# A change to a kernel

A Trainium2 kernel in raw Bass for eight cores. Each change is traced through the code before it is run; then its result is given, and at the end why.

## The inputs

From the reference program:

~~~python
D_MODEL = 1024
BATCH = 2
SEQ = 8192
DEPTH = 1
CHUNK = 64
MIX_WIDTH = D_MODEL
A_WIDTH = MIX_WIDTH // 2
B_WIDTH = MIX_WIDTH - A_WIDTH
GMLP_BLOCK = 128
A_HEADS = 4
A_HEAD_DIM = A_WIDTH // A_HEADS
CONV_WIDTH = 31
FFN_HIDDEN = ((8 * D_MODEL + 3 * 256 - 1) // (3 * 256)) * 256
IN_WIDTH = 2 * A_WIDTH + 2 * B_WIDTH
RMS_EPS = 1e-6
LN_EPS = 1e-5
def setup_inputs(seed: int = 0) -> dict:
    key = jax.random.key(seed)
    ks = jax.random.split(key, 20)
    f32 = jnp.float32
    d = D_MODEL
    inp = {}
    inp['x'] = jax.random.normal(ks[0], (BATCH, SEQ, d), f32)
    inp['norm1_g'] = 1.0 + 0.05 * jax.random.normal(ks[1], (d,), f32)
    inp['w_in'] = jax.random.normal(ks[2], (d, IN_WIDTH), f32) * d ** -0.5
    inp['gmlp_ln_g'] = 1.0 + 0.05 * jax.random.normal(ks[3], (A_WIDTH,), f32)
    inp['gmlp_ln_b'] = 0.02 * jax.random.normal(ks[4], (A_WIDTH,), f32)
    inp['gmlp_w_s'] = jax.random.normal(ks[5], (A_HEADS, GMLP_BLOCK, GMLP_BLOCK), f32) * GMLP_BLOCK ** -0.5
    inp['gmlp_b_s'] = 1.0 + 0.1 * jax.random.normal(ks[6], (A_HEADS, GMLP_BLOCK), f32)
    inp['conv_w'] = jax.random.normal(ks[7], (CONV_WIDTH, B_WIDTH), f32) * CONV_WIDTH ** -0.5
    inp['conv_b'] = 0.02 * jax.random.normal(ks[8], (B_WIDTH,), f32)
    inp['conv_ln_g'] = 1.0 + 0.05 * jax.random.normal(ks[9], (B_WIDTH,), f32)
    inp['conv_ln_b'] = 0.02 * jax.random.normal(ks[10], (B_WIDTH,), f32)
    inp['w_out'] = jax.random.normal(ks[11], (MIX_WIDTH, d), f32) * MIX_WIDTH ** -0.5
    inp['norm2_g'] = 1.0 + 0.05 * jax.random.normal(ks[12], (d,), f32)
    inp['w_gate'] = jax.random.normal(ks[13], (d, FFN_HIDDEN), f32) * d ** -0.5
    inp['w_up'] = jax.random.normal(ks[14], (d, FFN_HIDDEN), f32) * d ** -0.5
    inp['w_down'] = jax.random.normal(ks[15], (FFN_HIDDEN, d), f32) * FFN_HIDDEN ** -0.5
    inp['final_norm_g'] = 1.0 + 0.05 * jax.random.normal(ks[16], (d,), f32)
    return inp
~~~

## The kernel

This version passes the check below. Parts that the changes do not touch are left out, as marked.

~~~python
import numpy as np
from contextlib import ExitStack
import concourse.bass as bass
import concourse.mybir as mybir
from concourse.bass_utils import run_bass_kernel_spmd
F32 = mybir.dt.float32
BF16 = mybir.dt.bfloat16
AF = mybir.ActivationFunctionType
ALU = mybir.AluOpType
NCORES = 8
D = 1024
TOK = 2048
NT = TOK // 128
# ... lines 14 to 26 left out
HALO = 32
CW = 31
QUADS = 8
HSC = 540
RMS_EPS = 1e-6
LN_EPS = 1e-5
# ... lines 33 to 44 stand in the diff
def build_program():
    nc = bass.Bass("TRN2", target_bir_lowering=False)
    def din(name, shape, dt=F32):
        return nc.dram_tensor(name, list(shape), dt, kind="ExternalInput").ap()
    x_d = din("x", [TOK, D])
    xh_d = din("xh", [HALO, D])
    win_d = din("w_in", [128, 4 * 4096])
    wout_d = din("w_out", [8, 128, D])
    wg_d = din("w_gate", [128, FH * 8])
    wu_d = din("w_up", [128, FH * 8])
    wd_d = din("w_down", [128, FH // 128 * D])
# ... lines 56 to 58 left out
    wst_d = din("wst", [128, 512])
# ... lines 60 to 67 left out
    with ExitStack() as stack:
# ... lines 69 to 85 left out
        def sb(shape, dt):
            return place(region(int(np.prod(shape[1:])) * (4 if dt == F32 else 2)), shape, dt)
        def bank(i, n=512):
            return psall[:, i * 512:i * 512 + n]
        def bank16(i):
            return bank(i).bitcast(BF16)
        xres = sb([128, NT, D], F32)
        o_slot = [region(8192) for _ in range(2)]
        xsT = [place(o, [128, 8, 512], BF16) for o in o_slot]
# ... lines 95 to 101 stand in the diff
        hs = sb([128, 16, HSC], BF16)
        o_cw = region(8192)
        cw = place(o_cw, [128, 16 * QUADS, 32], BF16)
        cpk = sb([128, C_END], F32)
# ... lines 106 to 108 left out
        grow = sb([128, D], F32)
        stats = sb([128, 256], F32)
        o_xs = region(4096)
        xs = [place(o_xs + 2048 * i, [128, D], BF16) for i in range(2)]
        o_v = region(8192)
        vb = [place(o_v + 2048 * i, [128, 512], F32) for i in range(2)]
# ... lines 115 to 117 left out
        tmp = place(o_u + 4096, [128, 512], F32)
# ... lines 119 to 127 left out
        wstf = tmp.rearrange("p (h i) -> p h i", h=4)
        bsb = uT[0].rearrange("p (h i) -> p h i", h=4)
        ones = uT[1][:, 0:128]
        g1row = place(o_out, [128, D], F32)
        bsrow = place(o_out + 4096, [128, 512], F32)
        sigh = place(o_out + 8192, [128, 128], F32)
# ... lines 134 to 142 left out
        g3row = place(o_xs, [128, D], F32)
        ot = [place(o_out + 4096 * i, [128, D], F32) for i in range(4)]
        identf = cpk[:, C_ID:C_ID + 128]
        ss1, ss2, ss3 = stats[:, 0:17], stats[:, 17:33], stats[:, 33:49]
        r1, r2, r3 = stats[:, 49:66], stats[:, 66:82], stats[:, 82:98]
        mvv, mvc = stats[:, 98:130], stats[:, 130:162]
        rv, rc = stats[:, 162:178], stats[:, 178:194]
        bnv = [stats[:, 194 + 6 * i:200 + 6 * i] for i in range(2)]
        bnc = [stats[:, 206 + 6 * i:212 + 6 * i] for i in range(2)]
        eps = [stats[:, 218 + i:219 + i] for i in range(2)]
# ... lines 153 to 158 stand in the diff
        def dma_T(n):
            return s[f"d_T{n % 2}"], 16 * ((n - HALO_N - 1) // 2 + 1)
        def glu_of(g, k):
            return 4 * g + k
        def staging(m):
            if m in (2, 3):
                return hst2[m - 2], s[f"d_hst{m}"], 16
            return hst[m % 2], s[f"d_hst{m % 2}"], 16 * ((m - 4) // 2 + 2 if m >= 4 else 1)
        def load_count(p):
# ... lines 168 to 173 stand in the diff
        ZU_BANKS = [2, 3, 2, 3]
        F_BANKS = [4, 6, 4, 6]
        F3_BANKS = [0, 6, 0, 6]
        PG_BANKS, PU_BANKS = [2, 3], [4, 5]
        PD_BANKS = [6, 0]
        def sync_program(sp):
            def load_x_first(t):
                sp.dma_start(out=xres[:, t, :], in_=x_v[:, t, :]).then_inc(s[f"d_x{t}"], 16)
            sp.dma_start(out=g1row[0:1, :], in_=rows_d[0:1, 0:D]).then_inc(s["d_g1"], 16)
            load_x_first(0)
            sp.dma_start(out=cpk[:], in_=cpk_d).then_inc(s["d_cpk"], 16)
            load_x_first(1)
            sp.dma_start(out=bsrow[0:1, :], in_=bsb_d[0:1, :]).then_inc(s["d_bs"], 16)
# ... lines 187 to 193 stand in the diff
                m = glu_of(g, k)
                lo = HALO + 512 * g
                sp.wait_ge(s["v_glu"], m + 1)
                buf, done, _ = staging(m)
                sp.dma_start(out=h_d[128 * k:128 * k + 128, lo:lo + 512], in_=buf).then_inc(done, 16)
            def load_hs(g, hf):
                for k in (2 * hf, 2 * hf + 1):
                    _, done, value = staging(glu_of(g, k))
                    sp.wait_ge(done, value)
                if g == 0:
                    sp.wait_ge(s["d_hsth"], 16)
                else:
                    sp.wait_ge(s["p_cv"], 4 * (g - 1) + 2 * hf + 2)
                for sh in range(4):
                    lo = 512 * g + HALO - 28 - sh
                    sp.dma_start(out=hs[32 * sh:32 * sh + 32, 8 * hf:8 * hf + 8, :],
                                 in_=h_v[:, 8 * hf:8 * hf + 8, lo:lo + HSC]).then_inc(s[f"d_hs{hf}"], 16)
            def transpose_tile(n):
                sp.wait_ge(s["v_xs"], n + 1)
                if n <= NT:
                    g, j = (n - 1) // 4, (n - 1) % 4
                    out = xsT[g % 2]
                    if g >= 2:
                        sp.wait_ge(s["p_E1"], 4 * (g - 1))
                else:
                    g, j = (n - 1 - NT) // 4, (n - 1) % 4
                    out = hnT[g]
                    if g != 1:
                        sp.wait_ge(s["p_E1"], {0: 12, 2: 16, 3: 16}[g])
                    else:
# ... lines 224 to 238 stand in the diff
            transpose_tile(tile_of(6))
            transpose_tile(tile_of(7))
            load_hs(0, 0)
            load_hs(0, 1)
            for g in range(1, NG):
                if g == NG - 1:
                    sp.wait_ge(s["v_xs"], NT + 1)
                    sp.dma_start(out=grow[:], in_=rows_d[:, D:2 * D]).then_inc(s["d_g2"], 16)
                store_h(g, 0)
# ... lines 248 to 251 left out
                if g < NG - 1:
                    for k in range(4):
                        sp.wait_ge(s["a_sq1"], tile_of(4 * g + k) + 1)
# ... lines 255 to 278 left out
        def pool_program(gp):
            n_eps = [0]
            def rsqrt(out, var, e, done, npart=128):
# ... lines 282 to 285 left out
                gp.wait_ge(s["g_eps"], n_eps[0])
                gp.tensor_tensor(out=out, in0=eps[i][0:npart, :], in1=half[0:npart, :], op=ALU.pow).then_inc(s[done], 1)
            def x_rsqrt(n):
                npart = HALO if n == HALO_N else 128
                gp.wait_ge(s["a_sq1"], n + 1)
                rsqrt(r1[0:npart, n:n + 1], ss1[0:npart, n:n + 1], RMS_EPS, "g_r1", npart)
            def v_rsqrt(t):
                gp.wait_ge(s["v_vst"], t + 1)
                rsqrt(rv[:, t:t + 1], mvv[:, 2 * t + 1:2 * t + 2], LN_EPS, "g_rv")
            def c_rsqrt(t):
                gp.wait_ge(s["v_cst"], t + 1)
                rsqrt(rc[:, t:t + 1], mvc[:, 2 * t + 1:2 * t + 2], LN_EPS, "g_rc")
                gp.wait_ge(s["g_rc"], t + 1)
                gp.tensor_scalar(out=nc_[:, t:t + 1], in0=mvc[:, 2 * t:2 * t + 1], scalar1=rc[:, t:t + 1], scalar2=-1.0,
                                 op0=ALU.mult, op1=ALU.mult).then_inc(s["g_nc"], 1)
            def h_rsqrt(t):
                gp.wait_ge(s["a_sq2"], t + 1)
                rsqrt(r2[:, t:t + 1], ss2[:, t:t + 1], RMS_EPS, "g_r2")
# ... lines 304 to 318 stand in the diff
                    gp.wait_ge(s["p_gu"], 2 * NG * OFFS[p - 1])
                parts = ((0, HEAD, f"d_wa_{b}"), (HEAD, n, f"d_wb_{b}"))
                if p == 0:
                    parts = (parts[0], (HEAD, HEAD + 1, "d_wm"), (HEAD + 1, n, "d_wb_0"))
                for lo, hi, done in parts:
                    if p == 0 and lo == HEAD:
                        gp.wait_ge(s["d_hs1"], 64 * NG)
                    lo, hi = 1024 * lo, 1024 * hi
                    gp.dma_start(out=wgb[b][:, lo:hi], in_=wg_d[:, f0 + lo:f0 + hi]).then_inc(s[done], 16)
                    gp.dma_start(out=wub[b][:, lo:hi], in_=wu_d[:, f0 + lo:f0 + hi]).then_inc(s[done], 16)
            def load_down(p):
                b, n, f0 = p % 2, PORTIONS[p], OFFS[p] * 1024
# ... lines 331 to 352 stand in the diff
                if i == 1:
                    for hf in range(2):
                        gp.wait_ge(s[f"d_hs{hf}"], 64)
                    gp.dma_start(out=wout, in_=wout_d.rearrange("c p n -> p c n")).then_inc(s["d_wout"], 16)
# ... lines 357 to 362 left out
                else:
                    gp.wait_ge(s["p_zu"], 4 * NG)
# ... lines 365 to 370 left out
            gp.wait_ge(*dma_T(1 + NT + 9))
# ... lines 372 to 374 left out
            for n in range(2 * NT - 1, 2 * NT + 1):
                gp.wait_ge(*dma_T(n))
            for p in range(1, NP):
                load_gate_up(p)
# ... lines 379 to 385 stand in the diff
                for b in banks:
                    if b in held:
                        pe.wait_ge(*held[b])
            def transposes(n, b, npart=128):
                wait_bank(b)
                pe.wait_ge(s["v_xs"], n + 1)
                for dc in range(8):
                    ins = pe.transpose(out=bank16(b)[:, dc * 128:dc * 128 + npart],
                                       in_=xs[n % 2][0:npart, dc * 128:(dc + 1) * 128],
                                       identity=identb[0:npart, 0:npart])
                ins.then_inc(s["p_T"], 1)
# ... lines 397 to 420 stand in the diff
            def z_v(g, j):
                t, b = 4 * g + j, ZV_BANKS[j]
# ... lines 423 to 429 stand in the diff
            def spatial(g, h):
                b = SP_BANKS[h]
                wait_bank(b)
                pe.wait_ge(s["v_wst"], 2)
                for j in range(4):
                    pe.wait_ge(s["v_vn"], 4 * g + j + 1)
                    ins = pe.matmul(bank(b)[:, 128 * j:128 * j + 128], lhsT=vn[j][:, 128 * h:128 * h + 128],
                                    rhs=wsT[:, h, :], start=True, stop=True)
                ins.then_inc(s["p_sp"], 1)
                held[b] = (s["v_tmp"], 4 * g + h + 1)
            def z_u(g, h):
                b = ZU_BANKS[h]
# ... lines 442 to 448 stand in the diff
            def conv(g, k):
                b = k % 2
                wait_bank(b)
                pe.wait_ge(s["v_cw"], 1)
                pe.wait_ge(s[f"d_hs{k // 2}"], 64 * (g + 1))
                for q in range(QUADS):
                    for j in range(4):
                        ins = pe.matmul(bank(b)[32 * j:32 * j + 32, :], lhsT=cw[:, (4 * k + j) * QUADS + q, :],
                                        rhs=hs[:, 4 * k + j, 28 - 4 * q:28 - 4 * q + 512],
                                        start=(q == 0), stop=(q == QUADS - 1), tile_position=(0, 32 * j))
                ins.then_inc(s["p_cv"], 1)
                held[b] = (s["a_cT"], 4 * g + k + 1)
            def stage_E1(g):
                for ks in (range(3), range(3, 4)):
                    pe.wait_ge(s["a_cT"], 4 * g + ks[-1] + 1)
                    for j in range(4):
# ... lines 465 to 467 left out
                        for k in ks:
                            ins = pe.transpose(out=bank(b)[:, 128 * k:128 * k + 128],
# ... lines 470 to 473 left out
            def stage_E2(g):
                wait_bank(*E2_BANKS)
                for j in range(4):
                    pe.wait_ge(s["a_cn"], 4 * g + j + 1)
                    for k in range(4):
                        b, lo = E2_BANKS[k], 512 * (k % 2)
                        ins = pe.transpose(out=bank16(b)[:, lo + 128 * j:lo + 128 * j + 128],
# ... lines 481 to 484 left out
            def stage_F(g, j):
# ... lines 486 to 489 left out
                for hf in range(2):
                    for ec in (4, 5, 6, 7, 0, 1, 2, 3):
# ... lines 492 to 494 left out
                        ins = pe.matmul(bank(b + hf), lhsT=side[:, 128 * j:128 * j + 128],
# ... lines 496 to 498 left out
            def gate_up(ui, c):
# ... lines 500 to 508 left out
                for wt, bk, done in ((wgb[b], PG_BANKS[m % 2], "a_sl"), (wub[b], PU_BANKS[m % 2], "v_act")):
                    wait_bank(bk)
                    for dc in range(8):
                        ins = pe.matmul(bank(bk), lhsT=wt[:, 1024 * c + 128 * dc:1024 * c + 128 * dc + 128], rhs=hnT[g][:, dc, :],
# ... lines 513 to 515 left out
            def down(ui, j):
# ... lines 517 to 521 left out
                for hf in range(2):
                    for c in range(n):
                        ins = pe.matmul(bank(bk + hf), lhsT=actT[ui % 2][:, c, 128 * j:128 * j + 128],
# ... lines 525 to 527 left out
            def down_last(j):
                bk = PD_BANKS[j % 2]
                wait_bank(bk, bk + 1)
                for hf in range(2):
                    for i, (ui, c) in enumerate(LAST):
                        p = UNITS[ui][0]
                        if j == 0 and hf == 0:
                            pe.wait_ge(s[f"d_wd_{p % 2}"], 16 * load_count(p))
                            pe.wait_ge(s["v_act"], CHUNKS[ui] + c + 1)
                        ins = pe.matmul(bank(bk + hf), lhsT=actT[ui % 2][:, c, 128 * j:128 * j + 128],
                                        rhs=wdb[p % 2][:, 1024 * c + 512 * hf:1024 * c + 512 * hf + 512],
                                        start=(i == 0), stop=(i == len(LAST) - 1))
                    if j == 3 and hf == 0:
                        ins.then_inc(s["p_lh"], 1)
                ins.then_inc(s["p_dn"], 1)
                held[bk] = held[bk + 1] = (s["v_acc"], 4 * (NU - 2) + j + 1)
            pe.wait_ge(s["v_ones"], 1)
            pe.wait_ge(s["d_g1"], 16)
            for hf in range(2):
# ... lines 547 to 595 stand in the diff
                    for k in range(4):
                        conv(g, k)
                    stage_E1(g)
                    z_b(i, 1)
                    z_b(i, 2)
                    stage_E2(g)
                    z_b(i, 3)
# ... lines 603 to 631 left out
        def scalar_program(act):
# ... lines 633 to 639 left out
            def x_square(t):
                act.wait_ge(s[f"d_x{t % 4}"], 16 * (t // 4 + 1))
                n = tile_of(t)
                square(xres[:, t, :], 128, ss1[:, n:n + 1], "a_sq1", n + 1)
# ... lines 644 to 646 left out
            def y_square(t):
                if t < NT - 1:
                    act.wait_ge(s["v_acc"], FINAL + t + 1)
                    square(xres[:, t, :], 128, ss3[:, t:t + 1], "a_sq3", t + 1)
                else:
                    act.wait_ge(s["v_lh"], 1)
                    square(xres[:, t, 0:512], 128, ss3[:, t:t + 1], "a_sq3", t + 1)
                    act.wait_ge(s["v_acc"], FINAL + t + 1)
                    square(xres[:, t, 512:1024], 128, ss3h, "a_lh", 1)
            def evacuate(n, b, npart=128):
# ... lines 657 to 659 left out
                else:
                    out = xsT[0][:, :, 128 * n:128 * n + 128]
                act.copy(out=out, in_=bank16(b).rearrange("p (c t) -> p c t", c=8)[:, :, 0:npart]).then_inc(s["a_T"], 1)
            def gelu_v(t):
                act.wait_ge(s["p_zv"], t + 1)
                if t >= 2:
# ... lines 666 to 672 stand in the diff
                    act.wait_ge(s["v_ya"], 4 * g + h - 1)
                else:
                    act.wait_ge(s["v_bias"], 1)
                act.activation(out=uT[h % 2], in_=bank(ZU_BANKS[h]), func=AF.Gelu_apprx_tanh).then_inc(s["a_gu"], 1)
            def tanh(m, b):
                act.wait_ge(s["p_zb"], 2 * m + 1)
                if m >= 2:
                    act.wait_ge(s["v_glu"], m - 1)
                act.activation(out=sig[m % 2], in_=bank(b), func=AF.Tanh, scale=0.5).then_inc(s["a_th"], 1)
            def evacuate_conv(g, k):
                act.wait_ge(s["p_cv"], 4 * g + k + 1)
                act.activation(out=cT[g % 2][:, k, :], in_=bank(k % 2), func=AF.Identity,
                               bias=cpk[:, C_CB + k:C_CB + k + 1], scale=1.0).then_inc(s["a_cT"], 1)
            def c_normal(t):
# ... lines 687 to 694 left out
                act.activation(out=cn[j], in_=bank(E1_BANKS[j]), func=AF.Identity, scale=rc[:, t:t + 1],
                               bias=nc_[:, t:t + 1]).then_inc(s["a_cn"], 1)
            def silu_conv(g, k):
                lo = 512 * (k % 2)
# ... lines 699 to 701 left out
                act.activation(out=yTb[:, k, :], in_=bank16(E2_BANKS[k])[:, lo:lo + 512], func=AF.Silu,
                               scale=cpk[:, C_LG + k:C_LG + k + 1], bias=cpk[:, C_LB + k:C_LB + k + 1]).then_inc(s["a_si"], 1)
            def silu(ui, c):
                m = CHUNKS[ui] + c
                act.wait_ge(s["p_gu"], 2 * m + 1)
                if m >= 2:
                    act.wait_ge(s["v_act"], m - 1)
                act.activation(out=sl[m % 2], in_=bank(PG_BANKS[m % 2]), func=AF.Silu).then_inc(s["a_sl"], 1)
            act.wait_ge(s["v_ones"], 1)
# ... lines 711 to 718 stand in the diff
            evacuate(1, 1)
            x_square(3)
            evacuate(2, 0)
# ... lines 722 to 742 stand in the diff
                        evacuate_conv(g, k)
                    c_normal(4 * g)
                    tanh(glu_of(i, 1), ZB_BANKS[1][0])
# ... lines 746 to 748 left out
                    tanh(glu_of(i, 2), ZB_BANKS[2][0])
                    for k in range(4):
                        silu_conv(g, k)
# ... lines 752 to 757 stand in the diff
                    for j in range(4):
                        h_square(4 * g + j)
            g = NG - 1
# ... lines 761 to 776 left out
            for ui in range(2, NU):
                for c in range(PORTIONS[UNITS[ui][0]]):
                    silu(ui, c)
# ... lines 780 to 788 stand in the diff
            act.dma_start(out=y_v[:, NT - 1, 512:1024], in_=ot[3][:, 512:1024]).then_inc(s["d_yh"], 16)
        def vector_program(dve):
            small = [0]
            def step(ins):
                small[0] += 1
                ins.then_inc(s["v_small"], 1)
            def after_small():
                dve.wait_ge(s["v_small"], small[0])
            def scale_xs(n, src, rr, npart=128, row=grow):
                if n - 2 > HALO_N:
                    dve.wait_ge(*dma_T(n - 2))
                elif n >= 2:
                    dve.wait_ge(s["p_T"], n - 1)
                dve.scalar_tensor_tensor(out=xs[n % 2][0:npart, :], in0=src, scalar=rr, in1=row[0:npart, :], op0=ALU.mult,
                                         op1=ALU.mult).then_inc(s["v_xs"], 1)
# ... lines 804 to 810 stand in the diff
                scale_xs(1 + NT + t, xres[:, t, :], r2[:, t:t + 1])
            def glu(m, b):
                dve.wait_ge(s["a_th"], m + 1)
                dve.wait_ge(s["p_zb"], 2 * m + 2)
                if m >= 4:
                    _, done, value = staging(m)
                    dve.wait_ge(done, value - 16)
                dve.scalar_tensor_tensor(out=staging(m)[0], in0=sig[m % 2], scalar=1.0, in1=bank(b), op0=ALU.add,
                                         op1=ALU.mult).then_inc(s["v_glu"], 1)
            def v_stats(t):
                dve.wait_ge(s["a_gv"], t + 1)
# ... lines 822 to 856 left out
                dve.tensor_tensor(out=xres[:, t, :], in0=xres[:, t, :], in1=bank(b, 1024), op=ALU.add).then_inc(s["v_res"], 1)
            def multiply(ui, c):
# ... lines 859 to 863 left out
                dve.tensor_tensor(out=actT[ui % 2][:, c, :], in0=sl[m % 2], in1=bank(PU_BANKS[m % 2]),
                                  op=ALU.mult).then_inc(s["v_act"], 1)
            def accumulate(ui, j):
                t = 4 * UNITS[ui][1] + j
                dve.wait_ge(s["p_dn"], 4 * ui + j + 1)
                dve.tensor_tensor(out=xres[:, t, :], in0=xres[:, t, :], in1=bank(PD_BANKS[j % 2], 1024),
                                  op=ALU.add).then_inc(s["v_acc"], 1)
            def accumulate_last(j):
                t, bk = NT - 4 + j, PD_BANKS[j % 2]
                if j == 3:
                    dve.wait_ge(s["p_lh"], 1)
                    dve.tensor_tensor(out=xres[:, t, 0:512], in0=xres[:, t, 0:512], in1=bank(bk), op=ALU.add).then_inc(
                        s["v_lh"], 1)
                    dve.wait_ge(s["p_dn"], 4 * (NU - 2) + j + 1)
                    dve.tensor_tensor(out=xres[:, t, 512:1024], in0=xres[:, t, 512:1024], in1=bank(bk + 1),
                                      op=ALU.add).then_inc(s["v_acc"], 1)
                else:
                    dve.wait_ge(s["p_dn"], 4 * (NU - 2) + j + 1)
                    dve.tensor_tensor(out=xres[:, t, :], in0=xres[:, t, :], in1=bank(bk, 1024), op=ALU.add).then_inc(
                        s["v_acc"], 1)
# ... lines 884 to 896 stand in the diff
            def output(t):
                dve.wait_ge(s["g_r3"], t + 1)
                if t == 0:
                    dve.wait_ge(s["d_g3"], 16)
                if t >= 4:
                    dve.wait_ge(s[f"d_y{t % 4}"], 16 * (t // 4))
                dve.scalar_tensor_tensor(out=ot[t % 4], in0=xres[:, t, :], scalar=r3[:, t:t + 1], in1=g3row[:],
                                         op0=ALU.mult, op1=ALU.mult).then_inc(s["v_out"], 1)
            dve.memset(ones, 1.0).then_inc(s["v_ones"], 1)
            dve.wait_ge(s["d_cpk"], 16)
# ... lines 907 to 919 stand in the diff
                v_stats(4 * i + 1)
# ... lines 921 to 942 stand in the diff
                    for h in range(4):
                        ins = dve.scalar_tensor_tensor(out=biasT[:, h, :], in0=bank(7)[:, 128 * h:128 * h + 128],
                                                       scalar=cpk[:, C_LNB + h:C_LNB + h + 1], in1=bsb[:, h, :],
                                                       op0=ALU.mult, op1=ALU.add)
# ... lines 947 to 953 stand in the diff
                    glu(glu_of(i, 0), ZB_BANKS[0][1])
                    for j in range(4):
                        c_stats(4 * g + j)
                    glu(glu_of(i, 1), ZB_BANKS[1][1])
                    if i + 1 == NG:
                        hn_tile(1)
                    glu(glu_of(i, 2), ZB_BANKS[2][1])
                    if i + 1 == NG:
                        hn_tile(2)
# ... lines 963 to 980 stand in the diff
                            xs_tile(4 * (i + 1) + j)
                        elif j < 2 and i + 1 == NG:
# ... lines 983 to 1034 left out
def kernel(x, norm1_g, w_in, gmlp_ln_g, gmlp_ln_b, gmlp_w_s, gmlp_b_s, conv_w, conv_b,
# ... lines 1036 to 1038 left out
    B, SEQ, _ = x.shape
    xf = x.reshape(B * SEQ, D)
    cores_per_batch = NCORES // B
    def row(v):
# ... lines 1043 to 1049 left out
    cpk = np.zeros((128, C_END), np.float32)
    cpk[:, C_LG:C_LG + 4] = cols(conv_ln_g)
    cpk[:, C_LB:C_LB + 4] = cols(conv_ln_b)
    cpk[:, C_CB:C_CB + 4] = cols(conv_b)
    cpk[:, C_GT:C_GT + 4] = cols(gmlp_ln_g)
    cpk[:, C_LNB:C_LNB + 4] = cols(gmlp_ln_b)
    cpk[:, C_CWQ:C_CWQ + 16 * QUADS] = cwq
    cpk[:, C_ID:C_ID + 128] = np.eye(128, dtype=np.float32)
    cpk[:, C_ID32:C_ID32 + 32] = np.tile(np.eye(32, dtype=np.float32), (4, 1))
    wst = np.ascontiguousarray(f(gmlp_w_s).transpose(2, 0, 1).reshape(128, 512))
    bsb = np.ascontiguousarray(row(gmlp_b_s))
    def by_rows(w, width):
# ... lines 1062 to 1070 stand in the diff
    for c in range(NCORES):
        r0 = c * TOK
        if c % cores_per_batch == 0:
            xh = np.zeros((HALO, D), np.float32)
        else:
            xh = np.ascontiguousarray(xf[r0 - HALO:r0])
        m = dict(shared)
        m["x"] = np.ascontiguousarray(xf[r0:r0 + TOK])
# ... lines 1079 to 1084 left out
~~~

## The check

Each version is built for the chip and then run in the instruction-level simulator with its race detector on. The run must end, and the outputs must be finite and agree with the reference within bounds. A version can fail by a data race, a semaphore race, a deadlock, NaN or inf, wrong values, a read of memory that it has not written, or a refusal by the build. The simulator fills memory that was never written with NaN and refuses most reads of bytes that still belong to an earlier tile.

## Change 1, to the kernel above

~~~diff
--- before.py
+++ after.py
@@ -33,12 +33,12 @@
 C_LG, C_LB, C_CB, C_GT, C_LNB, C_CWQ, C_ID, C_ID32 = 0, 4, 8, 12, 16, 20, 148, 276
 C_END = 308
 SEMS = (
-    "d_cpk", "d_g1", "d_xh", "d_x0", "d_x1", "d_x2", "d_x3", "d_wb0", "d_wb1", "d_wv0", "d_wv1", "d_wu", "d_wst", "d_bs", "d_wout",
+    "d_cpk", "d_g1", "d_xh", "d_x0", "d_x1", "d_x2", "d_x3", "d_wb0", "d_wb1", "d_wb2", "d_wb3", "d_wv0", "d_wv1", "d_wu", "d_wst", "d_bs", "d_wout",
     "d_g2", "d_g3", "d_wa_0", "d_wa_1", "d_wb_0", "d_wb_1", "d_wm", "d_wd_0", "d_wd_1", "d_hsth", "d_hst0", "d_hst1", "d_hst2", "d_hst3", "d_hs0", "d_hs1",
     "d_T0", "d_T1", "d_y0", "d_y1", "d_y2", "d_y3", "d_yh",
-    "a_warm", "a_bs", "a_sq1", "a_T", "a_gv", "a_gu", "a_th", "a_thh", "a_cT", "a_cn", "a_si", "a_sq2", "a_sl", "a_sq3", "a_lh", "a_oh",
+    "a_warm", "a_bs", "a_sq1", "a_T", "a_gv", "a_gu", "a_th", "a_thh", "a_cT", "a_cn", "a_si", "a_sq2", "a_sl", "a_sq3", "a_lh", "a_std", "a_oh",
     "v_small", "v_grow", "v_cw", "v_wst", "v_ones", "v_bias", "v_xs", "v_glu", "v_gluh", "v_vst", "v_vn", "v_tmp", "v_ya", "v_cst",
-    "v_res", "v_act", "v_acc", "v_lh", "v_og", "v_out",
+    "v_res", "v_act", "v_acc", "v_lh", "v_eps", "v_r3", "v_og", "v_out",
     "p_T", "p_g", "p_bs", "p_rs", "p_zh", "p_zb", "p_zv", "p_sp", "p_zu", "p_cv", "p_E1", "p_E2", "p_F", "p_gu", "p_dn", "p_lh",
     "g_half", "g_eps", "g_r1", "g_rv", "g_rc", "g_nc", "g_r2", "g_r3",
 )
@@ -95,7 +95,9 @@
         cT = [place(o, [128, 4, 512], F32) for o in o_slot]
         o_win = region(32768)
         win_f = place(o_win, [128, 4 * 4096], BF16)
-        win = win_f.rearrange("p (q c n) -> p q c n", q=4, c=8)
+        win_b = win_f[:, 0:8192].rearrange("p (k c n) -> p k c n", k=4, c=8)
+        win_v = win_f[:, 8192:12288].rearrange("p (c n) -> p c n", c=8)
+        win_u = win_f[:, 12288:16384].rearrange("p (c n) -> p c n", c=8)
         o_wout = region(16384)
         wout_f = place(o_wout, [128, 8 * D], BF16)
         wout = wout_f.rearrange("p (c n) -> p c n", c=8)
@@ -153,6 +155,8 @@
         nc_ = stats[:, 224:240]
         half = stats[:, 220:221]
         ss3h = stats[:, 221:222]
+        ss3e = stats[:, 222:223]
+        std = stats[:, 223:224]
         HALO_N = 4
         def tile_of(t):
             return t if t < 4 else t + 1
@@ -168,6 +172,7 @@
             return p // 2 + 1
         ZB_BANKS = [(2, 3), (4, 5), (2, 3), (4, 5)]
         ZV_BANKS = [2, 3, 4, 5]
+        ZV0_BANKS = [6, 7, 0, 1]
         E1_BANKS = [6, 7, 0, 1]
         E2_BANKS = [6, 6, 7, 7]
         SP_BANKS = [0, 1, 0, 1]
@@ -187,7 +192,6 @@
             load_x_first(2)
             load_x_first(3)
             sp.dma_start(out=xh[0:HALO, :], in_=xh_d).then_inc(s["d_xh"], 16)
-            sp.dma_start(out=wstf[:], in_=wst_d.rearrange("p (h i) -> p h i", h=4)).then_inc(s["d_wst"], 16)
             def load_x(t):
                 sp.dma_start(out=xres[:, t, :], in_=x_v[:, t, :]).then_inc(s[f"d_x{t % 4}"], 16)
             def store_h(g, k):
@@ -224,15 +228,17 @@
                         sp.wait_ge(s["p_sp"], 16)
                 sp.dma_start_transpose(out=out[:, :, 128 * j:128 * j + 128], in_=xs[n % 2]).then_inc(s[f"d_T{n % 2}"], 16)
             sp.wait_ge(s["d_wb0"], 16)
+            sp.dma_start(out=wstf[:], in_=wst_d.rearrange("p (h i) -> p h i", h=4)).then_inc(s["d_wst"], 16)
+            store_h(0, 0)
+            store_h(0, 1)
+            sp.wait_ge(s["d_wb3"], 16)
             sp.wait_ge(s["a_sq1"], 4)
             for k in range(4):
                 load_x(4 + k)
-            store_h(0, 0)
-            store_h(0, 1)
+            store_h(0, 2)
             sp.wait_ge(s["v_gluh"], 1)
             sp.dma_start(out=h_d[:, 0:HALO].rearrange("(k c) t -> c k t", c=128),
                          in_=hsth.rearrange("p (k t) -> p k t", k=4)).then_inc(s["d_hsth"], 16)
-            store_h(0, 2)
             transpose_tile(tile_of(4))
             store_h(0, 3)
             transpose_tile(tile_of(5))
@@ -304,15 +310,6 @@
             def y_rsqrt(t):
                 gp.wait_ge(s["a_sq3"], t + 1)
                 rsqrt(r3[:, t:t + 1], ss3[:, t:t + 1], RMS_EPS, "g_r3")
-            def y_rsqrt_last():
-                gp.wait_ge(s["a_sq3"], NT)
-                gp.wait_ge(s["a_lh"], 1)
-                i = n_eps[0] % 2
-                gp.tensor_scalar(out=eps[i], in0=ss3[:, NT - 1:NT], scalar1=ss3h, scalar2=RMS_EPS, op0=ALU.add,
-                                 op1=ALU.add).then_inc(s["g_eps"], 1)
-                n_eps[0] += 1
-                gp.wait_ge(s["g_eps"], n_eps[0])
-                gp.tensor_tensor(out=r3[:, NT - 1:NT], in0=eps[i], in1=half, op=ALU.pow).then_inc(s["g_r3"], 1)
             def load_gate_up(p):
                 b, n, f0 = p % 2, PORTIONS[p], OFFS[p] * 1024
                 if p >= 2:
@@ -331,22 +328,23 @@
                 if p >= 2:
                     gp.wait_ge(s["p_dn"], 4 * NG * (p - 1))
                 gp.dma_start(out=wdb[b][:, 0:1024 * n], in_=wd_d[:, f0:f0 + 1024 * n]).then_inc(s[f"d_wd_{b}"], 16)
-            def load_win(q, lo, hi, done):
-                lo, hi = 4096 * q + lo, 4096 * q + hi
+            def load_win(lo, hi, done):
                 gp.dma_start(out=win_f[:, lo:hi], in_=win_d[:, lo:hi]).then_inc(s[done], 16)
             gp.memset(half, -0.5).then_inc(s["g_half"], 1)
             gp.wait_ge(s["g_half"], 1)
-            gp.wait_ge(s["d_x0"], 16)
-            load_win(0, 0, 2048, "d_wv0")
             x_rsqrt(0)
-            load_win(0, 2048, 4096, "d_wv1")
+            gp.wait_ge(s["d_x1"], 16)
+            load_win(0, 2048, "d_wb0")
             x_rsqrt(1)
-            load_win(1, 0, 4096, "d_wb0")
+            load_win(2048, 4096, "d_wb1")
             x_rsqrt(2)
-            load_win(2, 0, 4096, "d_wb1")
+            load_win(8192, 10240, "d_wv0")
             x_rsqrt(3)
-            load_win(3, 0, 4096, "d_wu")
+            load_win(10240, 12288, "d_wv1")
             x_rsqrt(4)
+            load_win(4096, 6144, "d_wb2")
+            load_win(6144, 8192, "d_wb3")
+            load_win(12288, 16384, "d_wu")
             for i in range(NG):
                 for j in range(4):
                     v_rsqrt(4 * i + j)
@@ -379,7 +377,6 @@
                 load_down(p)
             for t in range(NT - 1):
                 y_rsqrt(t)
-            y_rsqrt_last()
         def tensor_program(pe):
             held = {}
             def wait_bank(*banks):
@@ -397,24 +394,36 @@
                 held[b] = (s["a_T"], n + 1)
             def z_b(g, k):
                 m = glu_of(g, k)
-                pe.wait_ge(s[f"d_wb{k // 2}"], 16)
+                pe.wait_ge(s[f"d_wb{k}"], 16)
                 bg, ba = ZB_BANKS[k]
-                for b, c0 in ((bg, 256 + 128 * (k % 2)), (ba, 128 * (k % 2))):
+                for b, c0 in ((bg, 128), (ba, 0)):
                     wait_bank(b)
                     for dc in range(8):
-                        ins = pe.matmul(bank(b), lhsT=win[:, 1 + k // 2, dc, c0:c0 + 128], rhs=xsT[g % 2][:, dc, :],
+                        ins = pe.matmul(bank(b), lhsT=win_b[:, k, dc, c0:c0 + 128], rhs=xsT[g % 2][:, dc, :],
                                         start=(dc == 0), stop=(dc == 7))
                     ins.then_inc(s["p_zb"], 1)
                     held[b] = (s["v_glu"], m + 1)
+            def z_b_first():
+                pe.wait_ge(s["d_wb0"], 16)
+                bg, ba = ZB_BANKS[0]
+                wait_bank(bg, ba)
+                for hf in range(2):
+                    pe.wait_ge(s["a_T"], 2 * hf + 2)
+                    for b, c0 in ((bg, 128), (ba, 0)):
+                        for dc in range(8):
+                            ins = pe.matmul(bank(b)[:, 256 * hf:256 * hf + 256], lhsT=win_b[:, 0, dc, c0:c0 + 128],
+                                            rhs=xsT[0][:, dc, 256 * hf:256 * hf + 256], start=(dc == 0), stop=(dc == 7))
+                        if hf == 1:
+                            ins.then_inc(s["p_zb"], 1)
+                            held[b] = (s["v_glu"], 1)
             def z_halo():
                 wait_bank(6, 7)
                 pe.wait_ge(s["a_T"], HALO_N + 1)
-                pe.wait_ge(s["d_wb0"], 16)
-                pe.wait_ge(s["d_wb1"], 16)
                 for k in range(4):
-                    for b, c0 in ((6, 256 + 128 * (k % 2)), (7, 128 * (k % 2))):
+                    pe.wait_ge(s[f"d_wb{k}"], 16)
+                    for b, c0 in ((6, 128), (7, 0)):
                         for dc in range(8):
-                            ins = pe.matmul(bank(b)[:, HALO * k:HALO * k + HALO], lhsT=win[:, 1 + k // 2, dc, c0:c0 + 128],
+                            ins = pe.matmul(bank(b)[:, HALO * k:HALO * k + HALO], lhsT=win_b[:, k, dc, c0:c0 + 128],
                                             rhs=xsTh[:, dc, :], start=(dc == 0), stop=(dc == 7))
                 ins.then_inc(s["p_zh"], 1)
                 held[6] = held[7] = (s["v_gluh"], 1)
@@ -423,7 +432,7 @@
                 wait_bank(b)
                 pe.wait_ge(*dma_T(tile_of(t)))
                 for dc in range(8):
-                    ins = pe.matmul(bank(b), lhsT=xsT[g % 2][:, dc, 128 * j:128 * j + 128], rhs=win[:, 0, dc, :],
+                    ins = pe.matmul(bank(b), lhsT=xsT[g % 2][:, dc, 128 * j:128 * j + 128], rhs=win_v[:, dc, :],
                                     start=(dc == 0), stop=(dc == 7))
                 ins.then_inc(s["p_zv"], 1)
                 held[b] = (s["a_gv"], t + 1)
@@ -442,7 +451,7 @@
                 wait_bank(b)
                 pe.wait_ge(s["d_wu"], 16)
                 for dc in range(8):
-                    ins = pe.matmul(bank(b), lhsT=win[:, 3, dc, 128 * h:128 * h + 128], rhs=xsT[g % 2][:, dc, :],
+                    ins = pe.matmul(bank(b), lhsT=win_u[:, dc, 128 * h:128 * h + 128], rhs=xsT[g % 2][:, dc, :],
                                     start=(dc == 0), stop=(dc == 7))
                 ins.then_inc(s["p_zu"], 1)
                 held[b] = (s["a_gu"], 4 * g + h + 1)
@@ -547,49 +556,42 @@
                 ins = pe.matmul(bank(4 + hf), lhsT=ones[0:1, :], rhs=g1row[0:1, 512 * hf:512 * hf + 512], start=True, stop=True)
             ins.then_inc(s["p_g"], 1)
             held[4] = held[5] = (s["v_grow"], 1)
-            pe.wait_ge(s["d_bs"], 16)
-            pe.matmul(bank(6), lhsT=ones[0:1, :], rhs=bsrow[0:1, :], start=True, stop=True).then_inc(s["p_bs"], 1)
-            held[6] = (s["a_bs"], 1)
             pe.wait_ge(s["v_small"], 1)
             def z_v_half(j, hf):
-                b = ZV_BANKS[j]
+                b = ZV0_BANKS[j]
                 pe.wait_ge(s[f"d_wv{hf}"], 16)
                 if hf == 0:
                     wait_bank(b)
-                    pe.wait_ge(s["a_T"], j + 1)
                 for dc in range(4 * hf, 4 * hf + 4):
-                    ins = pe.matmul(bank(b), lhsT=xsT[0][:, dc, 128 * j:128 * j + 128], rhs=win[:, 0, dc, :],
+                    ins = pe.matmul(bank(b), lhsT=xsT[0][:, dc, 128 * j:128 * j + 128], rhs=win_v[:, dc, :],
                                     start=(dc == 0), stop=(dc == 7))
                 if hf == 1:
                     ins.then_inc(s["p_zv"], 1)
                     held[b] = (s["a_gv"], j + 1)
             transposes(0, 0)
             transposes(1, 1)
-            z_v_half(0, 0)
+            pe.wait_ge(s["d_bs"], 16)
+            pe.matmul(bank(6), lhsT=ones[0:1, :], rhs=bsrow[0:1, :], start=True, stop=True).then_inc(s["p_bs"], 1)
+            held[6] = (s["a_bs"], 1)
             transposes(2, 0)
-            z_v_half(1, 0)
             transposes(3, 1)
-            z_v_half(2, 0)
-            z_v_half(0, 1)
-            z_v_half(1, 1)
+            z_b_first()
             transposes(HALO_N, 0, HALO)
-            z_v_half(3, 0)
-            z_v_half(2, 1)
-            z_v_half(3, 1)
+            z_b(0, 1)
+            for hf in range(2):
+                for j in range(4):
+                    z_v_half(j, hf)
+            z_b(0, 2)
+            z_halo()
+            pe.wait_ge(s["v_ones"], 1)
+            pe.wait_ge(s["v_wst"], 2)
+            wait_bank(7)
+            pe.matmul(bank(7), lhsT=ones, rhs=tmp, start=True, stop=True).then_inc(s["p_rs"], 1)
+            held[7] = (s["v_bias"], 1)
+            z_b(0, 3)
             for i in range(NG):
                 g = i - 1
-                if i == 0:
-                    for k in range(4):
-                        if k == 2:
-                            z_halo()
-                        if k == 3:
-                            pe.wait_ge(s["v_ones"], 1)
-                            pe.wait_ge(s["v_wst"], 2)
-                            wait_bank(7)
-                            pe.matmul(bank(7), lhsT=ones, rhs=tmp, start=True, stop=True).then_inc(s["p_rs"], 1)
-                            held[7] = (s["v_bias"], 1)
-                        z_b(0, k)
-                else:
+                if i >= 1:
                     for j in range(4):
                         z_v(i, j)
                     z_b(i, 0)
@@ -666,7 +668,7 @@
                     act.wait_ge(s["v_vn"], t - 1)
                 else:
                     act.wait_ge(s["v_xs"], HALO_N + 1)
-                act.activation(out=vb[t % 2], in_=bank(ZV_BANKS[t % 4]), func=AF.Gelu_apprx_tanh).then_inc(s["a_gv"], 1)
+                act.activation(out=vb[t % 2], in_=bank((ZV0_BANKS if t < 4 else ZV_BANKS)[t % 4]), func=AF.Gelu_apprx_tanh).then_inc(s["a_gv"], 1)
             def gelu_u(g, h):
                 act.wait_ge(s["p_zu"], 4 * g + h + 1)
                 if 4 * g + h >= 2:
@@ -711,8 +713,6 @@
             act.activation(out=junk[:, 0:128], in_=ones, func=AF.Square, scale=1.0 / 32.0).then_inc(s["a_warm"], 1)
             last_square.append((s["a_warm"], 1))
             x_square(0)
-            act.wait_ge(s["p_bs"], 1)
-            act.copy(out=bsb, in_=bank(6).rearrange("p (h i) -> p h i", h=4)).then_inc(s["a_bs"], 1)
             x_square(1)
             evacuate(0, 0)
             x_square(2)
@@ -722,21 +722,24 @@
             act.wait_ge(s["d_xh"], 16)
             square(xh[0:HALO, :], HALO, ss1[0:HALO, HALO_N:HALO_N + 1], "a_sq1", HALO_N + 1)
             evacuate(3, 1)
+            act.wait_ge(s["p_bs"], 1)
+            act.copy(out=bsb, in_=bank(6).rearrange("p (h i) -> p h i", h=4)).then_inc(s["a_bs"], 1)
+            tanh(glu_of(0, 0), ZB_BANKS[0][0])
             evacuate(HALO_N, 0, HALO)
             act.wait_ge(s["d_cpk"], 16)
+            tanh(glu_of(0, 1), ZB_BANKS[1][0])
             for i in range(NG):
                 g = i - 1
                 for j in range(4):
                     gelu_v(4 * i + j)
                 if i == 0:
-                    for k in range(4):
-                        if k == 2:
-                            act.wait_ge(s["p_zh"], 1)
-                            act.activation(out=sigh, in_=bank(6, 128), func=AF.Tanh, scale=0.5).then_inc(s["a_thh"], 1)
-                        tanh(glu_of(0, k), ZB_BANKS[k][0])
-                        if k >= 2:
-                            x_square(2 * k)
-                            x_square(2 * k + 1)
+                    tanh(glu_of(0, 2), ZB_BANKS[2][0])
+                    act.wait_ge(s["p_zh"], 1)
+                    act.activation(out=sigh, in_=bank(6, 128), func=AF.Tanh, scale=0.5).then_inc(s["a_thh"], 1)
+                    x_square(4)
+                    tanh(glu_of(0, 3), ZB_BANKS[3][0])
+                    x_square(5)
+                    x_square(6)
                 else:
                     tanh(glu_of(i, 0), ZB_BANKS[0][0])
                     for k in range(4):
@@ -752,6 +755,8 @@
                     tanh(glu_of(i, 3), ZB_BANKS[3][0])
                 for h in range(4):
                     gelu_u(i, h)
+                    if i == 0 and h == 0:
+                        x_square(7)
                     if 1 <= i < NG - 1:
                         x_square(4 * (i + 1) + h)
                 if i >= 1:
@@ -780,9 +785,16 @@
                     if c < 4 and NU - 5 <= ui - 1 < NU - 2:
                         y_square(4 * (ui - 1 - NU + 5) + c)
             for j in range(4):
+                if j == 2:
+                    act.wait_ge(s["a_sq3"], 1)
+                    act.activation(out=std, in_=ss3[:, 0:1], func=AF.Sqrt, scale=1.0).then_inc(s["a_std"], 1)
                 y_square(NT - 4 + j)
+            act.wait_ge(s["a_lh"], 1)
+            act.wait_ge(s["v_eps"], 1)
+            act.wait_ge(s["a_std"], 1)
+            act.activation(out=std, in_=ss3h, func=AF.Sqrt, scale=1.0, bias=ss3e).then_inc(s["a_std"], 1)
             act.wait_ge(s["v_og"], 1)
-            act.wait_ge(s["g_r3"], NT)
+            act.wait_ge(s["v_r3"], 1)
             act.activation(out=ot[3][:, 512:1024], in_=ot[3][:, 512:1024], func=AF.Identity,
                            scale=r3[:, NT - 1:NT]).then_inc(s["a_oh"], 1)
             act.wait_ge(s["a_oh"], 1)
@@ -804,7 +816,7 @@
             def xs_tile(t):
                 n = tile_of(t)
                 dve.wait_ge(s["g_r1"], n + 1)
-                scale_xs(n, xres[:, t, :], r1[:, n:n + 1], row=bank(4, 1024) if t < 2 else grow)
+                scale_xs(n, xres[:, t, :], r1[:, n:n + 1], row=bank(4, 1024) if t == 0 else grow)
             def hn_tile(t):
                 dve.wait_ge(s["g_r2"], t + 1)
                 dve.wait_ge(s["d_g2"], 16)
@@ -884,13 +896,17 @@
             def output_last():
                 t = NT - 1
                 dve.wait_ge(s["d_y3"], 16 * (t // 4))
+                dve.wait_ge(s["a_sq3"], NT)
+                dve.tensor_scalar(out=ss3e, in0=ss3[:, t:t + 1], scalar1=RMS_EPS, scalar2=1.0, op0=ALU.add,
+                                  op1=ALU.mult).then_inc(s["v_eps"], 1)
                 dve.wait_ge(s["v_lh"], 1)
                 dve.wait_ge(s["v_acc"], FINAL + NT)
                 for hf in (1, 0):
                     dve.tensor_tensor(out=ot[3][:, 512 * hf:512 * hf + 512], in0=xres[:, t, 512 * hf:512 * hf + 512],
                                       in1=g3row[:, 512 * hf:512 * hf + 512], op=ALU.mult).then_inc(s["v_og"], 1)
-                output(NT - 2)
-                dve.wait_ge(s["g_r3"], NT)
+                dve.wait_ge(s["a_std"], 2)
+                dve.reciprocal(out=r3[:, t:t + 1], in_=std).then_inc(s["v_r3"], 1)
+                dve.wait_ge(s["v_r3"], 1)
                 dve.wait_ge(s["v_og"], 2)
                 dve.tensor_scalar(out=ot[3][:, 0:512], in0=ot[3][:, 0:512], scalar1=r3[:, t:t + 1], scalar2=1.0,
                                   op0=ALU.mult, op1=ALU.mult).then_inc(s["v_out"], 1)
@@ -907,13 +923,19 @@
             step(dve.tensor_copy(out=identb[:], in_=identf))
             dve.wait_ge(s["p_g"], 1)
             xs_tile(0)
-            xs_tile(1)
             dve.tensor_copy(out=grow[:], in_=bank(4, 1024)).then_inc(s["v_grow"], 1)
             dve.wait_ge(s["v_grow"], 1)
+            xs_tile(1)
             xs_tile(2)
             xs_tile(3)
             dve.wait_ge(s["g_r1"], HALO_N + 1)
             scale_xs(HALO_N, xh[0:HALO, :], r1[0:HALO, HALO_N:HALO_N + 1], HALO)
+            id_b = cpk[:, C_ID32:C_ID32 + 32].unsqueeze(1).broadcast_to([128, 16 * QUADS, 32])
+            cw_b = cpk[:, C_CWQ:C_CWQ + 16 * QUADS].unsqueeze(2).broadcast_to([128, 16 * QUADS, 32])
+            dve.scalar_tensor_tensor(out=cw[:], in0=cw_b, scalar=0.5, in1=id_b, op0=ALU.mult, op1=ALU.mult).then_inc(
+                s["v_cw"], 1)
+            glu(glu_of(0, 0), ZB_BANKS[0][1])
+            glu(glu_of(0, 1), ZB_BANKS[1][1])
             for i in range(NG):
                 g = i - 1
                 v_stats(4 * i)
@@ -921,22 +943,19 @@
                 v_normal(4 * i)
                 v_stats(4 * i + 2)
                 v_normal(4 * i + 1)
-                if i == 0:
-                    glu(glu_of(0, 0), ZB_BANKS[0][1])
                 v_stats(4 * i + 3)
                 v_normal(4 * i + 2)
                 v_normal(4 * i + 3)
                 if i == 0:
-                    glu(glu_of(0, 1), ZB_BANKS[1][1])
                     dve.wait_ge(s["d_wst"], 16)
                     dve.memset(wstf[64:128, :, 0:64], 0.0).then_inc(s["v_wst"], 1)
                     dve.wait_ge(s["v_wst"], 1)
                     dve.tensor_copy(out=wsT[:], in_=wstf).then_inc(s["v_wst"], 1)
+                    glu(glu_of(0, 2), ZB_BANKS[2][1])
                     dve.wait_ge(s["a_thh"], 1)
                     dve.wait_ge(s["p_zh"], 1)
                     dve.scalar_tensor_tensor(out=hsth, in0=sigh, scalar=1.0, in1=bank(7, 128), op0=ALU.add,
                                              op1=ALU.mult).then_inc(s["v_gluh"], 1)
-                    glu(glu_of(0, 2), ZB_BANKS[2][1])
                     dve.wait_ge(s["v_wst"], 2)
                     dve.wait_ge(s["p_rs"], 1)
                     dve.wait_ge(s["a_bs"], 1)
@@ -947,7 +966,6 @@
                     ins.then_inc(s["v_bias"], 1)
                     xs_tile(4)
                     glu(glu_of(0, 3), ZB_BANKS[3][1])
-                    xs_tile(5)
                 else:
                     if i + 1 == NG:
                         hn_tile(0)
@@ -963,18 +981,16 @@
                     glu(glu_of(i, 3), ZB_BANKS[3][1])
                 for h in range(4):
                     gate_u(i, h)
-                    if i == 0 and h < 2:
-                        xs_tile(6 + h)
+                    if i == 0 and h == 0:
+                        xs_tile(5)
+                    elif i == 0 and h == 1:
+                        xs_tile(6)
+                        xs_tile(7)
                     elif h % 2 == 1 and 1 <= i < NG - 1:
                         xs_tile(4 * (i + 1) + h // 2)
                     elif h == 1 and i == NG - 1:
                         hn_tile(3)
-                if i == 0:
-                    id_b = cpk[:, C_ID32:C_ID32 + 32].unsqueeze(1).broadcast_to([128, 16 * QUADS, 32])
-                    cw_b = cpk[:, C_CWQ:C_CWQ + 16 * QUADS].unsqueeze(2).broadcast_to([128, 16 * QUADS, 32])
-                    dve.scalar_tensor_tensor(out=cw[:], in0=cw_b, scalar=0.5, in1=id_b, op0=ALU.mult, op1=ALU.mult).then_inc(
-                        s["v_cw"], 1)
-                else:
+                if i >= 1:
                     for j in range(4):
                         residual(4 * g + j)
                         if j >= 2 and i + 1 < NG:
@@ -1062,9 +1078,10 @@
         w = f(w).reshape(-1, 128, w.shape[1] // width, width)
         return np.ascontiguousarray(w.transpose(1, 2, 0, 3)).reshape(128, -1)
     wi = f(w_in)
-    wi = np.concatenate([wi[:, 512:1024], wi[:, 1024:1280], wi[:, 1536:1792], wi[:, 1280:1536], wi[:, 1792:2048],
-                         wi[:, 0:512]], axis=1)
-    shared = {"w_in": by_rows(wi, 512), "w_out": f(w_out).reshape(8, 128, D), "w_gate": by_rows(w_gate, 128),
+    glu = [wi[:, c:c + 128] for k in range(4) for c in (1024 + 128 * k, 1536 + 128 * k)]
+    wi = np.concatenate([by_rows(np.concatenate(glu, axis=1), 256), by_rows(wi[:, 512:1024], 512),
+                         by_rows(wi[:, 0:512], 512)], axis=1)
+    shared = {"w_in": wi, "w_out": f(w_out).reshape(8, 128, D), "w_gate": by_rows(w_gate, 128),
               "w_up": by_rows(w_up, 128), "w_down": by_rows(w_down, D),
               "rows": rows, "cpk": cpk, "wst": wst, "bsb": bsb}
     in_maps = []
~~~

### Trace

1. Hunks in the diff's order.
 - SEMS: gains d_wb2, d_wb3, a_std, v_eps, v_r3.
 - `win` is split into `win_b`, `win_v`, `win_u`.
 - `ss3e`, `std`: stats columns 222, 223. `ZV0_BANKS = [6, 7, 0, 1]`.
 - Sync: the wst load and `store_h(0, 0..2)` are reordered, with a d_wb3 wait.
 - Pool: `y_rsqrt_last` is removed; the `load_win` order changes.
 - PE: `z_b` slices, `z_b_first`, `z_halo`, `z_v` and `z_u` slices, new prologue.
 - ACT: gelu_v banks, a_bs moved, tanh and x_square reordered, two Sqrt on `std`.
 - DVE: grow row from tile 1, `output_last` rewritten, `cw` built early, glu and xs_tile reordered.
 - Host: w_in layout.

2. Weight layout. `by_rows(..., 256)` on eight 128-column pieces gives four blocks of 8*256 = 2048, in all 8192. Block k holds column 1024+128k first and 1536+128k second. `win_b[:, k, dc, 0:128]` is therefore a and 128:256 the gate, matching `(bg, 128), (ba, 0)`. v follows at 8192 and u at 12288. The halves 8192:10240 and 10240:12288 hold dc 0-3 and 4-7, as `z_v_half` expects. Each z_b k waits on its own `d_wb{k}`. Consistent.

3. Does `z_b_first` lose sums by starting twice in one bank? For bank 2, columns 0:256 finish their eight matmuls, then bank 3's, then columns 256:512 start. The Trainium skill's PSUM page states that `first_mm` clears bits over the bank but not data, and the first half is already complete. The loop waits a_T 2, then 4; ACT's order is evacuate 0, 1, 2, 3, so these mean tiles 0-1 and 0-3. p_zb gets exactly 2, as `tanh(0)` and `glu(0)` expect. Sums stand.

4. Banks of the prologue. Bank 6 takes the bs row, `held[6] = (a_bs, 1)`; `z_v_half(0, 0)` waits for it. Bank 7 is free. Bank 0 is held by the halo transpose, a_T 5; bank 1 by a_T 4. `z_halo` waits on banks 6 and 7, a_gv 1 and 2. The row-sum matmul on bank 7 waits v_gluh 1. gelu_v reads `ZV0_BANKS` for t < 4, the banks PE writes. `z_b(0, 2)` on banks 2 and 3 waits v_glu 1. No unordered pair among these.

5. Can the prologue stall? Sync waits d_wb0 (Pool issues it after d_x1 and x_rsqrt(0)), then v_glu 1 and 2. DVE reaches glu(0) and glu(1) before the NG loop; they need a_th 1 and 2 and p_zb 2 and 4. ACT gives tanh(0) after a_bs and tanh(1) after the halo evacuation, and PE feeds both before z_v. Then d_wb3 needs x_rsqrt(4), hence a_sq1 5, which ACT gives before evacuate(3, 1). The wst load is issued before store_h, so DVE's d_wst wait is met. load_x(4..7) then meets ACT's x_square(4..6). DVE's v_bias needs p_rs, whose v_wst 2 comes earlier on DVE. It advances.

6. Later tiles. xs_tile(4) has n = 5, so scale_xs waits p_T 4; n = 6 waits p_T 5; n = 7 waits dma_T(5), which sync issues after v_xs 6. x_square(7) follows gelu_u(0, 0), before xs_tile(7). `grow` is waited by v_grow 1 before xs_tile(1). Order holds. What else lives at `o_cw` is in left-out lines; `cw` still follows the halo scale on DVE.

7. Last-tile statistics. ss3e = ss3[15] + 1e-6 after a_sq3 16. ACT's warm Sqrt writes `std`, a_std 1; the second waits a_lh 1, v_eps 1 and a_std 1, and writes sqrt(ss3h + ss3e), a_std 2. DVE waits 2, takes the reciprocal into r3[15], v_r3 1; ACT and DVE wait for it. The columns clear eps (218, 219), half (220), ss3h (221) and nc_ (224 on). Sqrt on ACT and reciprocal on DVE suit their engines. The numbers are right.

8. What went with the removed lines of `output_last`? The diff deletes
 `output(NT - 2)`
 and `dve.wait_ge(s["g_r3"], NT)`. The second is replaced by the a_std and v_r3 waits. Does the first reappear? The hunk adds only the a_sq3 wait, the tensor_scalar, the a_std wait, the reciprocal and the v_r3 wait. No other hunk adds an `output` call, and the lines left out are the same in both versions.

9. Count v_out. Each `output(t)` increments once, and `output_last` once, at its closing tensor_scalar. Pool still runs `for t in range(NT - 1): y_rsqrt(t)`, so r3[:, 14] is made. The driver's calls are left out, but in the earlier version a remaining call for tile 14 would have made it run twice and lifted v_out to 17, out of step with one increment per tile. On the natural reading that was 14 calls, then tile 14, then tile 15: total 16. Now it is 14 + 1 = 15.

10. Consequence for the stores. The y stores on sync are in left-out lines. ot[2] is never rewritten after tile 10 (`ot[t % 4]`, 14 % 4 = 2). A store of tile 14 that waits v_out 15 would be released by tile 15's increment and send tile 10's result. The store of tile 15's first half, in step with sixteen increments, waits 16, which never comes. Sync stays at that wait and the run cannot end. Were the store keyed otherwise, row block 14 would be wrong instead.

11. Forecast. The prologue's riskiest access, bank 6 reused by z_v, is closed by `held[6] = (s["a_bs"], 1)`. The fault is the deleted `output(NT - 2)`: v_out ends one short on every schedule, so a hang on the final output wait is expected first; wrong values are the second possibility, resting on the unseen store lines.

Verdict before the run: it deadlocks (chance of passing: 7 in 100).

### Result

The version deadlocked.

~~~text
DeadlockException: Deadlock detected!
simulate(): machine quiescent with 5 timeline(s) still parked — deadlock:
  Core 0: SP is stuck at I-7342 (EventSemaphore, just before kernel.py:281): v_out (Sem178) is 15 and must be >= 16. Everything found on this core that adds to it has run; DVE I-6697 (TensorScalarPtr, kernel.py:911) is the last in program order.
  Core 0: DVE is stuck at I-7359 (EventSemaphore, just after kernel.py:911): barrier_Pool_Activation_PE_DVE_SP_release (Sem97) is 0 and must be >= 1. PL I-7364 (EventSemaphore) would add 4, but comes 1 instruction after I-7363, where PL is stuck.
  Core 0: PE is stuck at I-7357 (EventSemaphore, just after kernel.py:546): barrier_Pool_Activation_PE_DVE_SP_release (Sem97) is 0 and must be >= 1. PL I-7364 (EventSemaphore) would add 4, but comes 1 instruction after I-7363, where PL is stuck.
  Core 0: ACT is stuck at I-7355 (EventSemaphore, just after kernel.py:801): barrier_Pool_Activation_PE_DVE_SP_release (Sem97) is 0 and must be >= 1. PL I-7364 (EventSemaphore) would add 4, but comes 1 instruction after I-7363, where PL is stuck.
  Core 0: PL is stuck at I-7363 (EventSemaphore, just after kernel.py:293): barrier_Pool_Activation_PE_DVE_SP_gather (Sem96) is 3 and must be >= 4. SP I-7360 (Drain) would add 1, but comes 8 instructions after I-7342, where SP is stuck.
~~~

## Trying a fix

Steps 8 to 10 found this: SP waits for `v_out` 16, but DVE's last increment, in `output_last`, leaves 15, because `output(NT - 2)` was deleted. The repair must restore it before tile 15's increment; its old place, after the two `v_og` products, keeps the order.

~~~diff
--- before.py
+++ after.py
@@ -905,4 +905,5 @@
                     dve.tensor_tensor(out=ot[3][:, 512 * hf:512 * hf + 512], in0=xres[:, t, 512 * hf:512 * hf + 512],
                                       in1=g3row[:, 512 * hf:512 * hf + 512], op=ALU.mult).then_inc(s["v_og"], 1)
+                output(NT - 2)
                 dve.wait_ge(s["a_std"], 2)
                 dve.reciprocal(out=r3[:, t:t + 1], in_=std).then_inc(s["v_r3"], 1)
~~~

Tile 14 again gives the fifteenth `v_out` increment and tile 15 the sixteenth. The restored call waits for `g_r3` 15, which `y_rsqrt(14)` still gives, and no wait of ACT or Pool that leads there depends on tile 15's reciprocal. The remaining risk is a wrong value or a left-out overlap at `o_cw` that the deadlock hid; the first run reached the last store without a reported race, so that weighs little. Chance of passing: 90 in 100.

The patched version passed the check.

The run confirms the fifteenth and sixteenth increments of `v_out` and finds no fault that the deadlock hid, at `o_cw` included; the patched version was not run on a chip. The patch cures the fault: tile 14's output is computed as well as counted. No part of the change is given up. By the same waits the call could also stand before the loop over `(1, 0)`; that place was not run.

## Why change 1 failed

A wait for at least a value passes only when the increments that have run add up to it; the code's waits and the message show this. Before the change, `output(NT - 2)` in the same function supplied tile 14's count.

A chip would hang too: the missing increment is in no instruction stream, and the Trainium skill's page on debugging hangs names an unsatisfiable semaphore wait as a cause.

The trace in hindsight. The forecast was right, and steps 8 and 9 decided it. Step 9's fourteen earlier calls and step 10's wait for 16 rested on left-out lines; the two results settle both. Step 10's early release of tile 14's store, sending tile 10's data from `ot[2]`, follows if that store waits for 15, which is not printed; the failing run shows only the hang. It also settles step 5: the prologue advanced, since DVE, PE and ACT reached the closing barrier. The patched version's pass bears out step 7's numbers.

To carry over. When a tail function is rewritten, list every call among its removed lines and recount each semaphore those calls raised against every value waited for, and check that the work each value stands for is still done before it.
